# A change to a kernel

A Trainium2 kernel in raw Bass. Each change is traced through the code before it is run; then its result is given, and at the end why.

## The inputs

From the reference program:

~~~python
D_MODEL = 1024
BATCH = 1
SEQ = 512
DEPTH = 2
GRID_W = 64
Q_BLOCK = 128
N_BRANCHES = 4
BRANCH_WIDTH = 256
A_Q_HEADS = 4
A_KV_HEADS = 2
A_HEAD_DIM = 64
ROPE_THETA = 10000.0
SSM_HEADS = 4
SSM_HEAD_DIM = 64
SSM_GROUPS = 2
SSM_STATE = 128
SSM_CONV = 5
SSM_CHUNK = 128
DIFF_HEADS = 4
DIFF_QK_DIM = 32
DIFF_V_DIM = 64
REL_BUCKETS = 32
REL_MAX_DIST = 128
SGU_GROUPS = 4
SGU_GROUP_DIM = 64
SGU_CHUNK = 128
N_EXPERTS = 16
EC_CAPACITY = 2
D_FF_EXPERT = 1024
PLE_DIM = 256
EPS = 1e-6
IN_SIZES = (
    A_Q_HEADS * A_HEAD_DIM, A_KV_HEADS * A_HEAD_DIM, A_KV_HEADS * A_HEAD_DIM,
    SSM_HEADS * SSM_HEAD_DIM, SSM_HEADS * SSM_HEAD_DIM,
    SSM_GROUPS * SSM_STATE, SSM_GROUPS * SSM_STATE, SSM_HEADS, SSM_HEADS,
    DIFF_HEADS * 2 * DIFF_QK_DIM, DIFF_HEADS * 2 * DIFF_QK_DIM, DIFF_HEADS * DIFF_V_DIM,
    2 * SGU_GROUPS * SGU_GROUP_DIM,
)
IN_WIDTH = sum(IN_SIZES)
CONV_CH = SSM_HEADS * SSM_HEAD_DIM + 2 * SSM_GROUPS * SSM_STATE
N_MIXERS = 2
def setup_inputs(seed=0):
    out = dict(first_inputs(seed))
    for name, value in second_inputs(seed + 1).items():
        if name != "x":
            out[name + "_2"] = value
    return out
def setup_inputs(seed=0):
    import zlib
    import numpy as np
    out = dict(_drawn_inputs(seed))
    spreads = {}
    factors = {'g_qnorm': 6.839, 'g_knorm': 6.635, 'd_skip': 2.954, 'g_ple': 3.607, 'ffn_conv_b_2': 2.77}
    for name, (base, spread) in spreads.items():
        noise = np.random.default_rng([zlib.crc32(name.encode()), seed]).standard_normal(out[name].shape)
        drawn = base * np.exp(spread * noise) if base else spread * noise
        out[name] = __import__('jax').numpy.asarray(drawn.astype(out[name].dtype))
    for name, factor in factors.items():
        out[name] = (out[name] * factor).astype(out[name].dtype)
    return out
~~~

## The kernel

This version passes the check below. Parts that the changes do not touch are left out, as marked.

~~~python
import math
from contextlib import ExitStack, contextmanager
import concourse.bass as bass
import numpy as np
from concourse import mybir
F32 = mybir.dt.float32
F32R = mybir.dt.float32r
ALU = mybir.AluOpType
ACT = mybir.ActivationFunctionType
AXX = mybir.AxisListType.X
P = 128
S = 512
D = 1024
TB = S // P
# ... lines 15 to 41 left out
    def inc(self):
        self.made += 1
        return self.sem, 1
# ... lines 45 to 47 left out
    def ge(self, n):
        return self.sem, self.base + n
    def own(self):
        return self.sem, self.made
class Order:
    def __init__(self, eng, done):
        self.eng, self.done = eng, done
    def __call__(self, ins):
        ins.then_inc(*self.done.inc())
        self.eng.wait_ge(self.done.sem, self.done.made)
class Signals:
# ... lines 59 to 68 left out
    def part(self):
# ... lines 70 to 85 left out
    def __init__(self, steps, n, act=None, dve=None):
        self.steps, self.n, self.act, self.dve, self.needs, self.step_needs = steps, n, act, dve, None, {}
class Ring:
    def __init__(self, v, ctx, size, raw_slots, at=None):
        nc, sig = v.nc, v.sig
# ... lines 91 to 113 left out
        for at, src in srcs:
# ... lines 115 to 117 left out
    def high(self, act, n):
# ... lines 119 to 125 left out
        act.activation(self.w_hi[n % 2][:, 0:e], self.raw[n % self.RAW][:, 0:e], ACT.Copy).then_inc(*self.hi_made.inc())
    def rest(self, dve, n):
# ... lines 128 to 132 left out
        dve.tensor_tensor(self.w_lo[n % 2][:, 0:e], self.raw[n % self.RAW][:, 0:e], self.w_hi[n % 2][:, 0:e].bitcast(F32),
                          ALU.subtract).then_inc(*self.lo_made.inc())
class Dense:
    def __init__(self, v, ctx, tiles, raw_slots=3, banks=None, at=None, ring=None, first_banks=()):
        self.v, self.tiles = v, tiles
        sig = v.sig
# ... lines 139 to 150 left out
        self.bank, self.before, last_in = [], [], {}
# ... lines 152 to 176 left out
    def run(self, pool=None, after_load=None, side=None, lead=None, tail=None, following=()):
        v, tiles, first, flat, ring, n0 = self.v, self.tiles, self.first, self.flat, self.ring, self.n0
        act_n, dve_n, count = self.act_n, self.dve_n, len(self.tiles)
        nc, sig = v.nc, v.sig
# ... lines 181 to 309 left out
        def first_tile_by_rows(pe, n):
# ... lines 311 to 322 left out
            for kt in range(KT):
                pe.wait_ge(*lead.lo_done.ge(kt + 1))
                for out, steps in groups:
                    st, mv, of_w = steps[kt]
                    ins = pe.matmul(out, st[not of_w], mv[of_w], start=False, stop=(kt == KT - 1))
                    if kt == KT - 1:
                        last.append(ins)
            for i, ins in enumerate(last):
                ins.then_inc(*summed.inc())
# ... lines 332 to 376 left out
        for k, bank in enumerate(self.bank):
            v.bank_taken[id(bank)] = [act_took.ge(act_n[k]), dve_took.ge(dve_n[k])]
        sig.stage_end()
class Norm:
    tile, raw, behind, low_weights_second = 0, False, 0, False
    def __init__(self, v, turn, gains, sq, dense=None, groups=None):
        def sig(name):
            return v.sig(f"{name}{turn}")
        self.v, self.gains, self.sq, self.bank = v, gains, sq, v.ps[7]
# ... lines 386 to 438 left out
    def low(self, dve):
        v = self.v
        for kt in range(KT):
            dve.wait_ge(*self.hi_done.ge(kt + 1))
            dve.tensor_tensor(v.h_lo[:, kt, :], v.h_plain[:, kt, :], v.h_hi[:, kt, :].bitcast(F32), ALU.subtract).then_inc(*self.lo_done.inc())
# ... lines 444 to 467 left out
    def act_main(self, act):
        v = self.v
        for kt in range(KT):
            act.wait_ge(*self.scaled.ge(kt + 1))
            act.activation(v.h_hi[:, kt, :], v.h_plain[:, kt, :], ACT.Copy).then_inc(*self.hi_done.inc())
# ... lines 473 to 475 left out
class RawNorm(Norm):
    raw = True
    def __init__(self, v, turn, gains, sq, dense, groups, at, rows_at, low_at=None):
# ... lines 479 to 491 left out
    def raw_high(self, act, kt):
        act.wait_ge(*self.added(kt))
        act.activation(self.raw_hi[:, kt, :], self.v.x[:, kt, :], ACT.Copy, scale=self.gains[:, kt:kt + 1]).then_inc(*self.raw_high_done.inc())
    def raw_rest(self, dve, kt):
        dve.wait_ge(*self.raw_high_to(kt + 1))
        dve.scalar_tensor_tensor(out=self.raw_lo[:, kt, :], in0=self.v.x[:, kt, :], scalar=self.gains[:, kt:kt + 1], in1=self.raw_hi[:, kt, :].bitcast(F32),
                                 op0=ALU.mult, op1=ALU.subtract).then_inc(*self.raw_rest_done.inc())
# ... lines 499 to 537 left out
    def act_main(self, act):
        act.wait_ge(*self.rows.ge(1))
        act.activation(self.rows_kept[:], self.bank[:], ACT.Copy).then_inc(*self.rows_copied.inc())
# ... lines 541 to 557 left out
class RouterNorm(Norm):
# ... lines 559 to 561 left out
    def gain_router(self, dve):
        v = self.v
        dve.tensor_tensor(v.w_router[:], v.w_router[:], self.gains.unsqueeze(2).to_broadcast([P, KT, 16]), ALU.mult).then_inc(*self.gained.inc())
# ... lines 565 to 589 left out
class StartNorm(Norm):
# ... lines 591 to 610 left out
    def act_main(self, act):
        v = self.v
        super().act_main(act)
        for i in range(2):
            act.activation(v.rel_wide[:, i * S:(i + 1) * S], v.ps[3 + i][:], ACT.Copy).then_inc(*v.sig("rel_copied").inc())
class DoubleNorm(Norm):
# ... lines 617 to 619 left out
    def part(self, pe, kt):
# ... lines 621 to 652 left out
    def pe_before_tile(self, pe):
        self.part(pe, KT - 1).then_inc(*self.summed.inc())
# ... lines 655 to 663 left out
class RawDoubleNorm(RawNorm, DoubleNorm):
# ... lines 665 to 683 left out
    def sums(self, pe):
        self.part(pe, KT - 2)
        self.part(pe, KT - 1).then_inc(*self.summed.inc())
# ... lines 687 to 691 left out
    nc, sig = v.nc, v.sig
# ... lines 693 to 722 left out
def copy_to(dst):
    return lambda act, ps: act.activation(dst, ps[:, 0:dst.shape[-1]], ACT.Copy)
# ... lines 725 to 737 left out
class SmallValues:
    def __init__(self, v, layer):
        self.v, self.layer = v, slice(layer, layer + 1)
# ... lines 741 to 750 left out
    def act(self, act):
        v, c, prods, exps = self.v, self.v.col, self.prods, self.exps
        act.wait_ge(*prods.ge(2))
        act.activation(v.small[:, 2:3], v.small[:, 0:1], ACT.Exp).then_inc(*exps.inc())
        act.activation(v.small[:, 3:4], v.small[:, 1:2], ACT.Exp).then_inc(*exps.inc())
        act.activation(v.expa[:], c("a_log"), ACT.Exp).then_inc(*exps.inc())
# ... lines 757 to 767 left out
        at = COLS["conv_w"][0]
        dve.tensor_scalar(v.conv_half[:], v.cols[:, at:at + 36], 0.5, None, ALU.mult)
    def dve_lambda(self, dve):
# ... lines 771 to 773 left out
        order(dve.tensor_tensor(v.small[:, 4:5], v.small[:, 3:4], v.small[:, 2:3], ALU.subtract))
        order(dve.tensor_tensor(v.neg_lam, v.small[:, 4:5], c("lam_init")[:, 0:1], ALU.subtract))
def start_stage(v, norm, x_loaded):
    nc, sig = v.nc, v.sig
    W, K = REL_W, 1024
    v.rel_scratch = nc.dram_tensor("rel_scratch", [4, P * W], F32, kind="Internal").ap()
    def place(name, shape, at):
        return nc.alloc_sbuf_tensor_at(name, shape, F32, offset=v.layer_base + at)
    v.rel_wide, onehot, table = place("rel_wide", [P, W], 84 * K), place("bucket_onehot", [32, W], 64 * K), place("rel_table", [32, P], 68 * K)
# ... lines 783 to 826 left out
class MixerWork:
# ... lines 828 to 832 left out
    def __init__(self, v):
        nc, sig = v.nc, v.sig
        K = 1024
        def place(name, shape, at, dt=F32):
            return nc.alloc_sbuf_tensor_at(v.name(name), shape, dt, offset=v.layer_base + at)
        self.v, self.sig = v, sig
        self.br_hi, self.br_lo = place("branch_hi", [P, 8, S], 0, F32R), place("branch_lo", [P, 8, S], 16 * K, F32R)
# ... lines 840 to 844 left out
        self.xbc, self.z = place("xbc", [P, 6, S + 4], xbc_at), place("z", [P, 2, S], z_at)
        self.acc = place("merged", [P, KT, S], acc_at)
        self.gate = [place(f"gate{i}", [P, S], gate_at + 2 * K * i) for i in range(3)]
        self.m_hi, self.m_lo = place("merged_hi", [P, KT, S], e_at, F32R), place("merged_lo", [P, KT, S], e_at + 16 * K, F32R)
        self.uv = place("uv", [P, 4, S], xbc_at)
        self.ws, self.bs = place("w_spatial_t", [P, 4, P], xbc_at + 8 * K), place("b_spatial", [P, 2, P], xbc_at + 10 * K)
        self.v_tok = place("v_tok", [P, TB, 256], z_at)
        self.rel = place("rel_bias", [P, 4, 896], acc_at)
        self.dval, self.dq = place("dval", [P, TB, 256], acc_at + 14 * K), place("dq", [P, 2, S], acc_at + 18 * K)
        self.dk, self.o_c = place("dk", [P, 2, S], 0), place("o_c", [P, 2, S], 16 * K)
        self.conv_acc = [place(f"conv_acc{i}", [P, S], 2 * K * i) for i in range(2)]
        self.q, self.kd, self.kf, self.val = (place("q", [P, 2, S], e_at), place("k_twice", [P, 2, S], e_at + 4 * K), place("k", [P, S], e_at + 8 * K),
                                              place("val", [P, TB, P], e_at + 10 * K))
        places = [[e_at + 12 * K + 8 * K * i + 2 * K * r for r in range(4)] for i in range(2)] + [[8 * K, 10 * K, 24 * K, 26 * K]]
        self.probs = [[place(f"probs{i}{r}", [P, S], at) for r, at in enumerate(row)] for i, row in enumerate(places)]
        self.turned = [place(f"probs_t{j}", [P, TB, P], e_at + 28 * K + 2 * K * j) for j in range(2)]
        self.nmax = [place(f"nmax{i}", [P, 4], e_at + 32 * K + 64 * i) for i in range(4)]
        self.total = [place(f"total{i}", [P, 8], e_at + 32 * K + 64 * i + 32) for i in range(4)]
        self.cos, self.sin = place("cos", [P, S], 20 * K), place("sin", [P, S], 22 * K)
# ... lines 864 to 870 stand in the diff
        at = e_at + 8 * K
# ... lines 872 to 878 stand in the diff
    def branch(self, n, i):
        return self.br_hi[:, 2 * n + i, :], self.br_lo[:, 2 * n + i, :]
    def order(self, eng, ins):
        s = self.sig("mixer_order")
        ins.then_inc(*s.inc())
        eng.wait_ge(s.sem, s.made)
    def pe_mid(self, pe, slot):
# ... lines 886 to 889 left out
    def pe(self, pe, slot):
# ... lines 891 to 922 left out
        if slot == 54:
            self.ssm_g(pe, 1)
        for j, at in enumerate(self.SSM):
            if slot == at + 6:
                self.ssm_products(pe, j)
                self.ssm_from_states(pe, j)
        for j, at in enumerate(self.SSM):
# ... lines 930 to 937 stand in the diff
        for kind, units in (("diff", self.DIFF), ("gqa", self.GQA)):
            for u, (_, _, _, second, _) in enumerate(units):
                if second == slot:
                    self.copy_turned(act, kind, u, 1)
    def act(self, act, slot):
        for k, at in enumerate(self.CONV_GATE):
            if slot == at:
# ... lines 945 to 980 left out
            self.diff_high(act)
        if slot == 25:
            self.dt_log(act)
        if slot == 44:
            self.ssm_x_copy(act)
        if slot == 46:
            self.ssm_b_copy(act)
            self.ssm_decays(act)
# ... lines 989 to 995 stand in the diff
        if slot == 68:
            self.roots(act, "y_norm", 1, 256, self.decay[0:1], (self.v.ps[4],))
        if slot == 70:
            self.y_high(act)
    def dve(self, dve, slot):
        if slot == 5:
            self.sgu_scale(dve)
        if slot == 7:
# ... lines 1004 to 1006 left out
        for u, (at, norm, _, _, _) in enumerate(self.DIFF):
            if at == slot:
                self.diff_maxima(dve, u)
        for u, (at, norm, _, _, _) in enumerate(self.DIFF):
            if norm == slot:
                self.diff_normalise(dve, u)
        for u, (at, norm, _, _, out) in enumerate(self.GQA):
# ... lines 1014 to 1033 left out
                self.convolve(dve, k)
        if slot == 24:
            self.diff_low(dve)
        if slot == 27:
            self.dt_end(dve)
        for j, at in enumerate(self.SSM):
            if slot == at + 6:
# ... lines 1041 to 1046 stand in the diff
        for j, at in enumerate(self.SSM):
            if slot == at:
                self.ssm_operands(dve, j)
        if slot == 69:
            self.y_scale(dve)
        if slot == 70:
            self.y_low(dve)
    def pool(self, pool):
        sig = self.sig
# ... lines 1056 to 1072 stand in the diff
            last = pe.matmul(self.v.ps[2][:], ones[:], self.pair_sq[i][:], start=(i == 0), stop=(i == n - 1))
        last.then_inc(*self.sig(name + "_summed").inc())
    def roots(self, act, name, n, width, tiles, banks):
        summed, logs, rstd = (self.sig(name + s) for s in ("_summed", "_logs", "_rstd"))
        for i in range(n):
            act.wait_ge(*summed.ge(i + 1))
            act.activation(tiles[i][:], banks[i][:], ACT.Ln, scale=1.0 / width, bias=self.v.eps[:, 0:1]).then_inc(*logs.inc())
        for i in range(n):
            act.wait_ge(*logs.ge(i + 1))
            act.activation(tiles[i][:], tiles[i][:], ACT.Exp, scale=-0.5).then_inc(*rstd.inc())
# ... lines 1083 to 1097 left out
    def sgu_copy(self, act):
        for i in range(2):
            act.wait_ge(*self.sig("sgu_turned").ge(i + 1))
            act.activation(self.v_tok[:, :, i * P:(i + 1) * P], self.v.ps[3 + i][:].rearrange("p (b c) -> p b c", b=TB), ACT.Copy).then_inc(*self.sig("sgu_copied").inc())
# ... lines 1102 to 1110 left out
    def sgu_gate(self, dve):
        for i in range(2):
            dve.wait_ge(*self.sig("sgu_mixed").ge(i + 1))
            o = self.uv[:, 2 + i, :]
            self.order(dve, dve.tensor_tensor(o.rearrange("p (b t) -> p b t", b=TB), self.v.ps[5 + i][:].rearrange("p (b t) -> p b t", b=TB),
                                              self.bs[:, i:i + 1, :].to_broadcast([P, TB, P]), ALU.add))
            dve.tensor_tensor(o, o, self.uv[:, i, :], ALU.mult).then_inc(*self.sig("sgu_gated").inc())
    def sgu_high(self, act):
        for i in range(2):
            act.wait_ge(*self.sig("sgu_gated").ge(i + 1))
            act.activation(self.branch(3, i)[0], self.uv[:, 2 + i, :], ACT.Copy).then_inc(*self.sig("sgu_hi").inc())
    def sgu_low(self, dve):
        for i in range(2):
            hi, lo = self.branch(3, i)
            dve.wait_ge(*self.sig("sgu_hi").ge(i + 1))
            dve.tensor_tensor(lo, self.uv[:, 2 + i, :], hi.bitcast(F32), ALU.subtract).then_inc(*self.sig("sgu_lo").inc())
    def diff_scores(self, pe, u):
        b, qb = divmod(u, TB)
# ... lines 1129 to 1133 left out
        for r in range(4):
            rows = slice(32 * r, 32 * r + 32)
            pe.matmul(self.v.ps[4 + r][:], self.dq[rows, b, qb * P:(qb + 1) * P], self.dk[rows, b, :], start=True, stop=True).then_inc(*self.sig("diff_scored").inc())
    def diff_maxima(self, dve, u):
        b, qb = divmod(u, TB)
# ... lines 1139 to 1147 left out
    def diff_exps(self, act, u):
        for r in range(4):
            p = self.probs[u % 3][r][:]
            act.wait_ge(*self.sig("diff_maxed").ge(4 * u + r + 1))
            act.activation(p, p, ACT.Exp, bias=self.nmax[u % 3][:, r:r + 1], scale=-1.0, accum_out=self.total[u % 3][:, r:r + 1]).then_inc(*self.sig("diff_exped").inc())
# ... lines 1153 to 1173 left out
    def copy_turned(self, act, kind, u, j):
# ... lines 1175 to 1177 left out
        act.activation(self.turned[j][:], self.v.ps[2][:].rearrange("p (k q) -> p k q", q=P), ACT.Copy).then_inc(*self.sig(kind + "_copied").inc())
# ... lines 1179 to 1184 left out
    def val_copy(self, act):
        act.wait_ge(*self.sig("val_turned").ge(1))
        act.activation(self.val[:], self.v.ps[2][:].rearrange("p (b c) -> p b c", b=TB), ACT.Copy).then_inc(*self.sig("val_copied").inc())
    def values(self, pe, kind, u, val):
        b, qb = divmod(u, TB)
# ... lines 1190 to 1204 left out
    def diff_take(self, act, b):
        act.wait_ge(*self.sig("diff_pv").ge(TB * (b + 1)))
        act.activation(self.o_c[:, b, :], self.v.ps[3][:], ACT.Copy).then_inc(*self.sig("diff_taken").inc())
# ... lines 1208 to 1222 left out
    def diff_high(self, act):
        for i in range(2):
            act.wait_ge(*self.sig("diff_scaled").ge(i + 1))
            act.activation(self.branch(2, i)[0], self.o_c[:, i, :], ACT.Copy).then_inc(*self.sig("diff_hi").inc())
    def diff_low(self, dve):
        for i in range(2):
            hi, lo = self.branch(2, i)
            dve.wait_ge(*self.sig("diff_hi").ge(i + 1))
            dve.tensor_tensor(lo, self.o_c[:, i, :], hi.bitcast(F32), ALU.subtract).then_inc(*self.sig("diff_lo").inc())
# ... lines 1232 to 1250 left out
    def rope(self, dve):
# ... lines 1252 to 1254 left out
        for i, x in enumerate(self.qk_blocks()):
# ... lines 1256 to 1259 left out
            ins = dve.tensor_tensor(x, a, b, ALU.add)
            ins.then_inc(*self.sig("roped").inc())
            dve.wait_ge(*self.sig("roped").ge(i + 1))
    def keys_twice(self, act):
        act.wait_ge(*self.sig("roped").ge(1))
        for g in range(2):
            for r in range(2):
                act.activation(self.kd[64 * r:64 * r + 64, g, :], self.kf[64 * g:64 * g + 64, :], ACT.Copy).then_inc(*self.sig("keys_twice").inc())
    def gqa_scores(self, pe, u):
        b, qb = divmod(u, TB)
# ... lines 1270 to 1276 left out
        for j in range(2):
            rows = slice(64 * j, 64 * j + 64)
# ... lines 1279 to 1285 left out
    def gqa_exps(self, act, u):
# ... lines 1287 to 1290 left out
        for j in range(2):
            act.wait_ge(*self.sig("gqa_maxed").ge(2 * u + j + 1))
            act.activation(self.probs_of("gqa", u, j)[:], self.v.ps[4 + 2 * (u % 2) + j][:], ACT.Exp, bias=self.nmax[u % 4][:, j:j + 1],
# ... lines 1294 to 1301 left out
    def gqa_high(self, act, b):
        act.wait_ge(*self.sig("gqa_pv").ge(TB * (b + 1)))
        act.wait_ge(*self.sig("conv_gated").ge(6))
        act.activation(self.branch(0, b)[0], self.v.ps[3][:], ACT.Copy).then_inc(*self.sig("gqa_hi").inc())
    def gqa_low(self, dve, b):
        hi, lo = self.branch(0, b)
        dve.wait_ge(*self.sig("gqa_hi").ge(b + 1))
        dve.tensor_tensor(lo, self.v.ps[3][:], hi.bitcast(F32), ALU.subtract).then_inc(*self.sig("gqa_taken").inc())
    def convolve(self, dve, k):
# ... lines 1311 to 1315 left out
        for j in range(1, 5):
            ins = dve.scalar_tensor_tensor(out=acc, in0=self.xbc[:, k, j:j + S], scalar=cw[:, 5 * k + j:5 * k + j + 1], in1=acc, op0=ALU.mult, op1=ALU.add)
            if j < 4:
                self.order(dve, ins)
        ins.then_inc(*self.sig("conv_done").inc())
# ... lines 1321 to 1327 left out
    def dt_start(self, dve):
        dve.wait_ge(*self.dense.group_done(11))
        self.order(dve, dve.tensor_tensor(self.u[:], self.u[:], self.v.col("dt_bias").unsqueeze(1).to_broadcast([P, TB, 8]), ALU.add))
        dve.scalar_tensor_tensor(out=self.r1[:], in0=self.u[:], scalar=-1.0, in1=self.u[:], op0=ALU.mult, op1=ALU.max).then_inc(*self.sig("dt_dve").inc())
    def dt_exp(self, act):
        act.wait_ge(*self.sig("dt_dve").ge(1))
        act.activation(self.e1[:], self.r1[:], ACT.Exp, scale=-1.0).then_inc(*self.sig("dt_act").inc())
# ... lines 1335 to 1340 left out
    def dt_end(self, dve):
        r1 = self.r1[:]
        dve.wait_ge(*self.sig("dt_act").ge(2))
        self.order(dve, dve.tensor_scalar(r1, r1, 1.0, 1e-30, ALU.subtract, ALU.max))
# ... lines 1345 to 1349 left out
        dve.scalar_tensor_tensor(out=self.dta[:], in0=self.dt[:], scalar=-1.0, in1=self.v.expa[:].unsqueeze(1).to_broadcast([P, TB, 8]),
                                 op0=ALU.mult, op1=ALU.mult).then_inc(*self.sig("dta_ready").inc())
# ... lines 1352 to 1362 left out
    def ssm_x_copy(self, act):
        act.wait_ge(*self.sig("gqa_taken").ge(2))
        for i in range(2):
            act.wait_ge(*self.sig("ssm_x_turned").ge(i + 1))
            act.activation(self.x_tok[:, :, i * P:(i + 1) * P], self.v.ps[4 + i][:].rearrange("p (b c) -> p b c", b=TB), ACT.Copy).then_inc(*self.sig("ssm_x_copied").inc())
# ... lines 1368 to 1372 left out
    def ssm_b_copy(self, act):
        for g in range(2):
            act.wait_ge(*self.sig("ssm_b_turned").ge(g + 1))
            act.activation(self.b_tok[:, :, g * P:(g + 1) * P], self.v.ps[6 + g][:].rearrange("p (b c) -> p b c", b=TB), ACT.Copy).then_inc(*self.sig("ssm_b_copied").inc())
    def ssm_g(self, pe, g):
# ... lines 1378 to 1381 left out
        for b in range(TB):
            t = slice(b * P, (b + 1) * P)
            last = pe.matmul(self.v.ps[2][:, t], self.block(2 + g)[:, t], self.block(4 + g)[:, t], start=True, stop=True)
        last.then_inc(*self.sig("ssm_g").inc())
    def ssm_sums(self, pe):
        pe.wait_ge(*self.sig("dta_ready").ge(1))
        pe.wait_ge(*self.sig("ssm_tables").ge(16))
# ... lines 1389 to 1397 stand in the diff
        dve.wait_ge(*self.sig("ssm_g").ge(g + 1))
        if j >= 1:
            dve.wait_ge(*self.sig("weights_ready").ge(2 * j))
        dve.tensor_tensor(self.gm[:].rearrange("p (b l) -> p b l", b=TB), self.v.ps[2][:].rearrange("p (b l) -> p b l", b=TB),
                          self.v.tri[:, d:d + 1, :].to_broadcast([P, TB, P]), ALU.mult).then_inc(*self.sig("g_masked").inc())
        dve.wait_ge(*self.sig("ssm_x_copied").ge(2))
        dve.wait_ge(*self.sig("decays_ready").ge(1))
        if j >= 2:
            dve.wait_ge(*self.sig("y_summed").ge(j - 1))
        at = 4 * d + 2 * g
        x_dt = self.x_dt[j % 2][:].rearrange("p b (h q) -> p b h q", h=2)
        self.order(dve, dve.tensor_tensor(x_dt, self.x_tok[:, :, g * P:(g + 1) * P].rearrange("p b (h q) -> p b h q", h=2),
                                          self.dt[:, :, at:at + 2].unsqueeze(3).to_broadcast([P, TB, 2, 64]), ALU.mult))
        if j >= 1:
            dve.wait_ge(*self.sig("states_summed").ge(j))
        to_end = self.decays[:, 16 * d:16 * d + 16].rearrange("p (b h) -> p b h", b=TB)[:, :, 2 * g:2 * g + 2]
# ... lines 1414 to 1449 stand in the diff
        if j >= 1:
            pe.wait_ge(*self.sig("states_ready").ge(j))
        for m, b in enumerate(self.chunks(d)):
            last = pe.matmul(self.v.ps[7][:, m * P:(m + 1) * P], self.b_tok[:, b, g * P:(g + 1) * P], self.x_end[:, b, :], start=True, stop=True)
        last.then_inc(*self.sig("states_summed").inc())
    def ssm_carry(self, dve, j):
        g, d = divmod(j, 2)
# ... lines 1457 to 1461 left out
        for m in (1, 2):
            for i in range(2):
                at = 32 + self.chunks(d)[m] * 8 + 4 * d + 2 * g + i
                q = slice(i * 64, i * 64 + 64)
                ins = dve.scalar_tensor_tensor(out=prev[:, m, q], in0=prev[:, m - 1, q], scalar=self.decays[:, at:at + 1],
                                               in1=src[:, m * P + i * 64:m * P + i * 64 + 64], op0=ALU.mult, op1=ALU.add)
                if m == 1 or i == 0:
                    self.order(dve, ins)
        ins.then_inc(*self.sig("states_ready").inc())
    def ssm_weigh(self, dve, j):
        for i in range(2):
            dve.wait_ge(*self.sig("decay_exp").ge(2 * j + i + 1))
            dve.tensor_tensor(self.decay[i][:], self.decay[i][:], self.gm[:], ALU.mult).then_inc(*self.sig("weights_ready").inc())
    def ssm_products(self, pe, j):
        g, d = divmod(j, 2)
        pe.wait_ge(*self.sig("weights_ready").ge(2 * j + 2))
        if j == 0:
            pe.wait_ge(*self.sig("decays_ready").ge(1))
        if j == 2:
            pe.wait_ge(*self.sig("y_finished").ge(1))
        for b in range(TB):
            for i in range(2):
                last = pe.matmul(self.v.ps[3][64 * i:64 * i + 64, b * P:(b + 1) * P], self.x_dt[j % 2][:, b, 64 * i:64 * i + 64],
                                 self.decay[i][:, b * P:(b + 1) * P], start=(d == 0 and b == 0), stop=(d == 1 and b == TB - 1))
        last.then_inc(*self.sig("y_summed").inc())
    def ssm_from_states(self, pe, j):
        g, d = divmod(j, 2)
# ... lines 1489 to 1493 left out
        for m, b in enumerate(self.chunks(d)):
            t = slice((b + 1 - 2 * d) * P, (b + 2 - 2 * d) * P)
            last = pe.matmul(self.v.ps[6][:, t], self.prev[:, m, :], self.block(4 + g)[:, t], start=True, stop=True)
        last.then_inc(*self.sig("y_off_summed").inc())
    def ssm_off(self, dve, j):
        g, d = divmod(j, 2)
        lo, hi = (P, S) if d == 0 else (0, S - P)
        off = self.from_start[d][:, lo:hi]
# ... lines 1502 to 1507 left out
        dve.wait_ge(*self.sig("y_summed").ge(j + 1))
        self.order(dve, dve.scalar_tensor_tensor(out=y[:], in0=self.block(g), scalar=self.v.col("d_skip")[:, g:g + 1], in1=self.v.ps[3][:], op0=ALU.mult, op1=ALU.add))
        dve.wait_ge(*self.sig("y_off_ready").ge(j + 1))
        self.order(dve, dve.tensor_tensor(y[:, P:S], y[:, P:S], self.from_start[0][:, P:S], ALU.add))
        self.order(dve, dve.tensor_tensor(y[:, 0:S - P], y[:, 0:S - P], self.from_start[1][:, 0:S - P], ALU.add))
        dve.scalar_tensor_tensor(out=y[:], in0=y[:], scalar=0.5, in1=self.z[:, g, :], op0=ALU.mult, op1=ALU.mult).then_inc(*self.sig("y_finished").inc())
    def y_square(self, act):
        act.wait_ge(*self.sig("y_finished").ge(2))
        act.wait_ge(*self.sig("y_summed").ge(4))
        for g in range(2):
            act.activation(self.decay[g][:], self.y[g][:], ACT.Square).then_inc(*self.sig("y_squared").inc())
    def y_squares(self, pe):
        pe.wait_ge(*self.sig("y_squared").ge(2))
        for g in range(2):
            last = pe.matmul(self.v.ps[4][:], self.v.ones[:], self.decay[g][:], start=(g == 0), stop=(g == 1))
        last.then_inc(*self.sig("y_norm_summed").inc())
    def y_scale(self, dve):
        dve.wait_ge(*self.sig("y_norm_rstd").ge(1))
        for g in range(2):
            dve.scalar_tensor_tensor(out=self.y[g][:], in0=self.y[g][:], scalar=self.v.col("g_ssm")[:, g:g + 1], in1=self.decay[0][:],
                                     op0=ALU.mult, op1=ALU.mult).then_inc(*self.sig("y_scaled").inc())
    def y_high(self, act):
        for g in range(2):
            act.wait_ge(*self.sig("y_scaled").ge(g + 1))
            act.activation(self.branch(1, g)[0], self.y[g][:], ACT.Copy).then_inc(*self.sig("y_hi").inc())
    def y_low(self, dve):
        for g in range(2):
            hi, lo = self.branch(1, g)
            dve.wait_ge(*self.sig("y_hi").ge(g + 1))
            dve.tensor_tensor(lo, self.y[g][:], hi.bitcast(F32), ALU.subtract).then_inc(*self.sig("y_lo").inc())
# ... lines 1538 to 1540 left out
def mixer(v, lead, turn):
    nc, sig, layer = v.nc, v.sig, v.layer
# ... lines 1543 to 1549 left out
    def scaled_query(b):
        return lambda act, ps: act.activation(m.dq[:, b, :], ps[:], ACT.Copy, scale=32.0 ** -0.5)
    def channel_to(k):
        def take(act, ps):
            if k == 0:
                act.wait_ge(*sig("sgu_lo").ge(2))
            return act.activation(m.xbc[:, k, 2:S + 2], ps[:], ACT.Copy)
# ... lines 1557 to 1565 left out
    def diff_values_and_step(tb):
        def take(act, ps):
            act.activation(m.u[:, tb, :], ps[:, 256:264], ACT.Copy)
            return act.activation(m.dval[:, tb, :], ps[:, 0:256], ACT.Copy)
# ... lines 1570 to 1581 left out
    def merge(i, n, blk):
        def take(dve, ps):
# ... lines 1584 to 1591 left out
            return dve.scalar_tensor_tensor(out=m.m_lo[:, blk, :], in0=acc, scalar=0.5, in1=m.m_hi[:, blk, :].bitcast(F32), op0=ALU.mult, op1=ALU.subtract)
# ... lines 1593 to 1606 left out
    def side_loads(sp, n):
        if n == 2 and v.layer.start == 0:
            v.small_values.load(sp)
            sp.wait_ge(*sig("rel_copied").ge(2))
            for h in range(4):
                dst = v.rel_scratch[h:h + 1, :].rearrange("a (p r w) -> (a p) r w", r=4, w=REL_W)
                sp.dma_start(dst, v.rel_wide[32 * h:32 * h + 32, :].unsqueeze(1).to_broadcast([32, 4, REL_W])).then_inc(*v.rel_stored.dma())
# ... lines 1614 to 1616 left out
        if n == 3:
# ... lines 1618 to 1623 left out
            sp.dma_start(m.strict[:], v.io["c_strict"]).then_inc(*sig("ssm_tables").dma())
# ... lines 1625 to 1643 left out
    after = RouterNorm(v, turn, v.gain("g_moe"), v.h_plain, dense, range(len(dense.flat) - KT, len(dense.flat)))
# ... lines 1645 to 1651 left out
class PleProducts:
# ... lines 1653 to 1682 left out
    def keep(self, act, kt):
# ... lines 1684 to 1686 left out
        act.activation(self.kept[:, kt, :], self.banks[kt][:], ACT.Copy).then_inc(*self.copied.inc())
# ... lines 1688 to 1697 left out
    K = 1024
# ... lines 1699 to 1701 left out
class ExpertLoads:
# ... lines 1703 to 1718 left out
    def here(self, g):
        s = self.landing(g)
        return s.sem, s.base + 16 * ((g - 1) // self.RING + 1 if g else 1)
def moe(v, loads, norm, products, small):
    nc, sig = v.nc, v.sig
# ... lines 1724 to 1732 left out
    with ctx:
# ... lines 1734 to 1794 left out
        def vector_router(dve):
# ... lines 1796 to 1803 left out
            dve.tensor_tensor(lg[:], lg[:], few[:, 0, :].unsqueeze(2).to_broadcast([P, TB, NE]), ALU.add).then_inc(*shifted.inc())
# ... lines 1805 to 1807 left out
            dve.tensor_tensor(aff[:], aff[:], few[:, 2, :].unsqueeze(2).to_broadcast([P, TB, NE]), ALU.mult).then_inc(*normed.inc())
# ... lines 1809 to 1836 left out
        def vector_pair(dve, i):
# ... lines 1838 to 1849 left out
            for h in range(2):
                dve.wait_ge(*(at(front, i, 3) if h == 0 else at(used, i, NT)))
                ps, part = v.ps[6 + h][:].rearrange("p (k s) -> p k s", s=P), slice(4 * h, 4 * h + 4)
                dve.tensor_scalar(ye_hi[:, part, :], ps, weight[i % 2][:], None, ALU.mult).then_inc(y_high.sem, 1)
                dve.wait_ge(*at(y_high, i, h + 1))
                dve.scalar_tensor_tensor(out=ye_lo[:, part, :], in0=ps, scalar=weight[i % 2][:], in1=ye_hi[:, part, :].bitcast(F32),
                                         op0=ALU.mult, op1=ALU.subtract).then_inc(y_ready.sem, 1)
        def scalar_router(act):
# ... lines 1858 to 1862 left out
            act.activation(aff[:], lg[:], ACT.Exp).then_inc(*exped.inc())
            act.wait_ge(*turned.ge(1))
            act.activation(aff_t[0], v.ps[5][0:NE, :], ACT.Copy).then_inc(*t_copied.inc())
# ... lines 1866 to 1868 left out
            for n in range(8):
                h, tb = divmod(n, TB)
                act.wait_ge(*x_turned.ge(n + 1))
                act.activation(in_blocks(xs[:, tb, h * S:(h + 1) * S]), apart(x_bank(n)), ACT.Copy, scale=v.rstd[:, tb:tb + 1]).then_inc(*xs_ready.inc())
# ... lines 1873 to 1878 left out
        def scalar_pick_scatter(act, i):
            act.wait_ge(*at(oh_turned, i, 1))
            act.activation(onehot_t[i % 2][:], v.ps[4][:], ACT.Copy).then_inc(oh_t_ready.sem, 1)
        def scalar_turned(act, i, h):
            act.wait_ge(*at(h_turned, i, h + 1))
            act.activation(hid_t[:, h * 4:(h + 1) * 4, :], v.ps[2 * h][:].rearrange("p (k s) -> p k s", s=P), ACT.Copy).then_inc(h_taken.sem, 1)
# ... lines 1885 to 1940 left out
        def tensor_weights(pe, i, m, kh, lhs, banks):
# ... lines 1942 to 1949 left out
            if m == 1 and kh == 1:
                for q in quarters:
                    pe.wait_ge(*loads.here(i * NT + 4 * m + q))
# ... lines 1953 to 1957 left out
            else:
                for q in quarters:
                    pe.wait_ge(*loads.here(i * NT + 4 * m + q))
# ... lines 1961 to 2043 left out
        K = 1024
# ... lines 2045 to 2096 left out
def ple(v, lead, turn, following, next_norm):
    nc, sig, layer = v.nc, v.sig, v.layer
    def place(name, shape, at):
        return nc.alloc_sbuf_tensor_at(v.name(name), shape, F32, offset=v.layer_base + at * 1024)
# ... lines 2101 to 2116 left out
    after = next_norm(sq, dense, range(KT))
# ... lines 2118 to 2125 left out
def ffn(v, layer, lead, following, next_norm):
    nc, sig = v.nc, v.sig
    FB = 22
# ... lines 2129 to 2131 left out
    with ExitStack() as ctx:
# ... lines 2133 to 2139 left out
        steps = FB // 2
# ... lines 2141 to 2150 left out
        for s in range(steps):
# ... lines 2152 to 2168 left out
            def pre_act(act, s=s, i=i):
# ... lines 2170 to 2172 left out
                for b in range(2):
                    act.activation(y_hi[i][b][:], vacc[i][b][:], ACT.Copy).then_inc(*hi_done.inc())
            def pre_dve(dve, s=s, i=i):
                for b in range(2):
                    dve.wait_ge(*hi_done.ge(2 * s + b + 1))
                    dve.tensor_tensor(y_lo[i][b][:], vacc[i][b][:], y_hi[i][b][:].bitcast(F32), ALU.subtract).then_inc(*lo_done.inc())
# ... lines 2179 to 2202 left out
        after = next_norm(v.h_plain, dense, range(len(dense.flat) - KT, len(dense.flat)))
        dense.run(lead=lead, tail=after, following=following)
        return after
class ForgettingAttention:
    def __init__(self, v, ctx, dense_done):
        nc, sig = v.nc, v.sig
# ... lines 2209 to 2283 left out
    def exps(self, act, u):
        keys = (self.units[u][2] + 1) * P
        for j in range(2):
            p = self.probs[u % 3][j][:, 0:keys]
            act.wait_ge(*self.maxed.ge(2 * u + j + 1))
            act.activation(p, p, ACT.Exp, bias=self.nmax[u % 3][:, j:j + 1], scale=-1.0, accum_out=self.total[u % 3][:, j:j + 1]).then_inc(*self.exped.inc())
# ... lines 2290 to 2306 left out
    def copies(self, act, u):
# ... lines 2308 to 2310 left out
        for j in range(2):
            act.wait_ge(*self.probs_turned.ge(2 * u + j + 1))
            act.activation(self.turned[u % 2][j][:, 0:nk, :], self.t_ps[j][:, 0:nk * P].rearrange("p (k q) -> p k q", q=P), ACT.Copy).then_inc(*self.copied.inc())
# ... lines 2314 to 2326 left out
    def take_high(self, act, u):
        act.wait_ge(*self.pv_done.ge(u + 1))
        act.activation(self.o_hi[:, u // 4, :], self.o_ps[:], ACT.Copy).then_inc(*self.hi_taken.inc())
    def take_low(self, dve, u):
        n = u // 4
        dve.wait_ge(*self.hi_taken.ge(n + 1))
        dve.tensor_tensor(self.o_lo[:, n, :], self.o_ps[:], self.o_hi[:, n, :].bitcast(F32), ALU.subtract).then_inc(*self.lo_taken.inc())
def fox_first(v):
    return [[(0, w_rows(v.io["att_w_in_2"][0], at, 256))] for at in (D, 0)]
def fox(v, lead, following, next_norm):
    nc, sig = v.nc, v.sig
# ... lines 2338 to 2341 left out
    with ExitStack() as ctx:
# ... lines 2343 to 2362 left out
        def forget_sums(dve):
# ... lines 2364 to 2369 left out
            dve.tensor_tensor_scan(t[1][:], t[2][:], v.ones[0:H, 0:1].to_broadcast([H, S]), 0.0, ALU.add, ALU.mult).then_inc(*rows_ready.inc())
        def forget_logs(act):
            act.wait_ge(*f_dve.ge(1))
            act.activation(t[1][:], t[1][:], ACT.Exp, scale=-1.0).then_inc(*f_act.inc())
            act.wait_ge(*f_act.ge(1))
            act.activation(t[2][:], t[1][:], ACT.Ln, bias=v.ones[0:H, 0:1]).then_inc(*f_act.inc())
        def constants_r(act):
            act.activation(a.ident_r[:], v.ident[:], ACT.Copy).then_inc(*constants.inc())
            act.activation(a.mask_r[:], v.mask[:], ACT.Copy).then_inc(*constants.inc())
# ... lines 2379 to 2395 left out
        def forget_rows(sp, n):
# ... lines 2397 to 2401 left out
            if n >= 4 and (n - 4) % 3 == 0 and g < 4:
                if g >= 2:
                    sp.wait_ge(*a.maxed.ge(16 * (g - 1)))
                for i in range(4):
                    h = 4 * g + i
                    sp.dma_start(a.rows[g % 2][:, i, :], scratch[h:h + 1, :].to_broadcast([P, S])).then_inc(*a.rows_in.dma())
        dense = Dense(v, None, tiles, banks=v.ps[0:3], ring=v.ring, first_banks=v.ps[3:5])
        after = next_norm(v.h_plain, dense, range(len(dense.flat) - KT, len(dense.flat)))
        dense.run(after_load=forget_rows, side=a, lead=lead, tail=after, following=following)
        return after
class GatedRecurrence:
    C, NCH = 64, 8
    def __init__(self, v, ctx, dense_done):
        nc, sig = v.nc, v.sig
# ... lines 2416 to 2428 left out
        self.decay, self.lb, self.gain = sb("chunk_decays", [P, 2, self.NCH]), sb("lower_bound", [P, 4, 8]), sb("gain_half", [P, 8])
# ... lines 2430 to 2439 left out
    def steps(self, slot):
# ... lines 2441 to 2497 left out
    def sums(self, dve, g):
        for i in range(2):
# ... lines 2500 to 2506 left out
            dve.tensor_tensor(self.eend[i][:].rearrange("p (n c) -> p n c", c=self.C), bv[:, :, self.C - 1:self.C].to_broadcast([P, self.NCH, self.C]),
                              bv, ALU.subtract).then_inc(*self.b_ok.inc())
            self.order(dve, dve.tensor_scalar(self.f[:, i, :], self.f[:, i, :], -1.0, 1.0, ALU.mult, ALU.add))
    def exps(self, act, g):
        for i in range(2):
# ... lines 2512 to 2515 left out
            act.activation(self.eb[i][:], self.b_sum[:, i, :], ACT.Exp).then_inc(*self.e_ok.inc())
            act.activation(self.enb[i][:], self.b_sum[:, i, :], ACT.Exp, scale=-1.0).then_inc(*self.e_ok.inc())
            act.activation(self.eend[i][:], self.eend[i][:], ACT.Exp).then_inc(*self.e_ok.inc())
# ... lines 2519 to 2526 left out
    def order(self, dve, ins):
        ins.then_inc(*self.order_sig.inc())
# ... lines 2529 to 2545 left out
    def copy_k_state(self, act, h):
# ... lines 2547 to 2549 left out
        act.activation(self.ks_t[h % 2][:], self.kt_ps[:].rearrange("p (b d) -> p b d", b=TB), ACT.Copy).then_inc(*self.ktc_ok.inc())
    def mask(self, dve, h):
# ... lines 2552 to 2554 left out
        dve.tensor_tensor(self.masked[h % 2][:], self.a_ps[:].rearrange("p (b c) -> p b c", b=TB),
                          self.v.chunk_tri[:].unsqueeze(1).to_broadcast([P, TB, P]), ALU.mult).then_inc(*self.m_ok.inc())
# ... lines 2557 to 2568 left out
    def states(self, dve, h):
# ... lines 2570 to 2575 left out
        for n in range(1, self.NCH - 1):
            ins = dve.scalar_tensor_tensor(out=st[:, n + 1, :], in0=st[:, n, :], scalar=self.decay[:, i, n:n + 1],
# ... lines 2578 to 2580 left out
        ins.then_inc(*self.st_ok.inc())
# ... lines 2582 to 2594 left out
    def take_out(self, act, h):
# ... lines 2596 to 2600 left out
        act.activation(self.o[:, i, :], self.o_ps[:], ACT.Copy).then_inc(*self.oc_ok.inc())
# ... lines 2602 to 2604 left out
    def roots(self, act, g):
# ... lines 2606 to 2608 left out
        for h in (2 * g, 2 * g + 1):
            act.wait_ge(*self.ln_ok.ge(h + 1))
            act.activation(self.rs[h % 2][:], self.rs[h % 2][:], ACT.Exp, scale=-0.5).then_inc(*self.rstd_ok.inc())
# ... lines 2612 to 2617 left out
    def take_high(self, act, h):
        act.wait_ge(*self.scaled.ge(h + 1))
        act.activation(self.o_hi[:, h, :], self.o[:, h % 2, :], ACT.Copy).then_inc(*self.hi_taken.inc())
    def take_low(self, dve, h):
        dve.wait_ge(*self.hi_taken.ge(h + 1))
        dve.tensor_tensor(self.o_lo[:, h, :], self.o[:, h % 2, :], self.o_hi[:, h, :].bitcast(F32), ALU.subtract).then_inc(*self.lo_taken.inc())
def hgrn_first(v):
    return [[(0, w_rows(v.io["hgrn_w_in_2"][0], at, 256))] for at in (0, D)]
def hgrn(v, lead, following, next_norm):
    nc, sig = v.nc, v.sig
    w, w_out = v.io["hgrn_w_in_2"][0], v.io["hgrn_w_out_2"][0]
    c = v.col2
    with ExitStack() as ctx:
# ... lines 2631 to 2633 left out
        def bounds_act(act):
            act.wait_ge(*lbs.ge(1))
            act.activation(lb[:, 0, :], lb[:, 0, :], ACT.Exp).then_inc(*exps.inc())
            act.activation(lb[:, 1, :], lb[:, 1, :], ACT.Exp).then_inc(*exps.inc())
        def bounds_dve(dve):
            v.order(dve.tensor_tensor(lb[:, 2, :], c("lb0"), c("lb1"), ALU.max))
            v.order(dve.tensor_tensor(lb[:, 0, :], c("lb0"), lb[:, 2, :], ALU.subtract))
            dve.tensor_tensor(lb[:, 1, :], c("lb1"), lb[:, 2, :], ALU.subtract).then_inc(*lbs.inc())
# ... lines 2642 to 2677 left out
        after = next_norm(v.h_plain, dense, range(len(dense.flat) - KT, len(dense.flat)))
# ... lines 2679 to 2690 left out
        v.sig = Signals(nc, ctx)
        def sb(n, shape, dt=F32):
            return ctx.enter_context(nc.sbuf_tensor(n, shape, dt))
        v.ps = [ctx.enter_context(nc.psum_tensor(f"bank{i}", [P, S], F32)) for i in range(8)]
# ... lines 2695 to 2704 left out
        v.tri = sb("triangles", [P, 2, P])
# ... lines 2706 to 2776 left out
def shape_constants():
# ... lines 2778 to 2794 left out
    half, j = (i % 64) // 32, i % 16
# ... lines 2796 to 2822 left out
        at, wd = COLS[n]
# ... lines 2824 to 2844 left out
        at, wd = COLS2[n]
# ... lines 2846 to 2866 left out
~~~

## The check

Each version is built for the chip and then run in the instruction-level simulator with its race detector on. The run must end, and the outputs must be finite and agree with the reference within bounds. A version can fail by a data race, a semaphore race, a deadlock, NaN or inf, wrong values, a read of memory that it has not written, or a refusal by the build. The simulator fills memory that was never written with NaN and refuses most reads of bytes that still belong to an earlier tile.

## Change 1, to the kernel above

~~~diff
--- before.py
+++ after.py
@@ -864,7 +864,7 @@
         self.strict = place("strict_triangles", [P, 2, P], 4 * K)
         self.u, self.e1, self.l1, self.r1, self.dt, self.dta = (place(n, [P, TB, 8], 5 * K + 128 * i) for i, n in enumerate(
             ("dt_raw", "dt_exp", "dt_log", "dt_rest", "dt", "dta")))
-        self.decays = place("ssm_decays", [P, 64], 5 * K + 768)
+        self.decays, self.cum = place("ssm_decays", [P, 64], 5 * K + 768), place("ssm_log_decays", [P, 2, TB, 4], 5 * K + 128)
         self.sq = [place("squares0", [P, S], 6 * K), place("squares1", [P, S], z_at), place("squares2", [P, S], z_at + 2 * K)]
         self.pair_sq = [self.sq[0], self.kf]
         self.x_tok, self.b_tok = place("x_tok", [P, TB, 256], e_at), place("b_tok", [P, TB, 256], e_at + 4 * K)
@@ -872,7 +872,6 @@
         self.x_dt = [place(f"x_dt{i}", [P, TB, P], at + 2 * K * i) for i in range(2)]
         self.x_end, self.gm = place("x_end", [P, TB, P], at + 4 * K), place("g_masked", [P, S], at + 6 * K)
         self.from_start = [place(f"from_start{i}", [P, S], at + 8 * K + 2 * K * i) for i in range(2)]
-        self.steps = [place(f"decay_steps{i}", [P, TB, P], at + 12 * K + 2 * K * i) for i in range(2)]
         self.decay = [place(f"decay{i}", [P, S], at + 16 * K + 2 * K * i) for i in range(2)]
         self.y = [place(f"y{g}", [P, S], at + 20 * K + 2 * K * g) for g in range(2)]
         self.prev = place("prev_state", [P, 3, P], 6 * K)
@@ -930,8 +929,6 @@
             if slot == at + 2:
                 self.ssm_rows(pe, j)
                 self.ssm_states(pe, j)
-            if slot == at + 3:
-                self.ssm_start_rows(pe, j)
         if slot == 68:
             self.y_squares(pe)
     def act_mid(self, act, slot):
@@ -989,7 +986,6 @@
         for j, at in enumerate(self.SSM):
             if slot == at + 2:
                 self.ssm_exps(act, j)
-            if slot == at + 3:
                 self.ssm_start_exp(act, j)
         if slot == 67:
             self.y_square(act)
@@ -1041,6 +1037,7 @@
                 self.ssm_off(dve, j)
         for j, at in enumerate(self.SSM):
             if slot == at + 2:
+                self.ssm_exponents(dve, j)
                 self.ssm_carry(dve, j)
             if slot == at + 4:
                 self.ssm_weigh(dve, j)
@@ -1056,17 +1053,6 @@
         pool.wait_ge(*sig("sgu_lo").ge(2))
         pool.memset(self.xbc[:, :, 0:2], 0.0).then_inc(*sig("pads_zeroed").inc())
         pool.memset(self.xbc[:, :, S + 2:S + 4], 0.0).then_inc(*sig("pads_zeroed").inc())
-        pool.wait_ge(*sig("ssm_tables").ge(16))
-        pool.wait_ge(*sig("dta_ready").ge(1))
-        pool.wait_ge(*sig("ssm_x_copied").ge(2))
-        for j in range(4):
-            g, d = divmod(j, 2)
-            for i in range(2):
-                if j >= 1:
-                    pool.wait_ge(*sig("decay_rows").ge(2 * j - 1 + i))
-                at = 4 * d + 2 * g + i
-                pool.tensor_tensor(self.steps[i][:], self.strict[:, d:d + 1, :].to_broadcast([P, TB, P]),
-                                   self.dta[:, :, at:at + 1].to_broadcast([P, TB, P]), ALU.mult).then_inc(*sig("decay_steps_ready").inc())
     def sum_squares(self, pe, name, n, ones):
         pe.wait_ge(*self.sig(name + "_squared").ge(n))
         for i in range(n):
@@ -1389,9 +1375,11 @@
         pe.wait_ge(*self.sig("gqa_taken").ge(2))
         for d in range(2):
             pe.matmul(self.v.ps[3][:, 16 * d:16 + 16 * d], self.strict[:, d, :], self.dta[:, :, 4 * d:4 * d + 4], start=True, stop=True)
+            pe.matmul(self.v.ps[3][:, 64 + 16 * d:80 + 16 * d], self.v.tri[:, d, :], self.dta[:, :, 4 * d:4 * d + 4], start=True, stop=True)
         pe.matmul(self.v.ps[3][:, 32:64], self.v.ones[:], self.dta[:], start=True, stop=True).then_inc(*self.sig("decay_sums").inc())
     def ssm_decays(self, act):
         act.wait_ge(*self.sig("decay_sums").ge(1))
+        act.activation(self.cum[:].rearrange("p d b h -> p (d b h)"), self.v.ps[3][:, 64:96], ACT.Copy)
         act.activation(self.decays[:], self.v.ps[3][:, 0:64], ACT.Exp).then_inc(*self.sig("decays_ready").inc())
     def ssm_operands(self, dve, j):
         g, d = divmod(j, 2)
@@ -1414,36 +1402,39 @@
         dve.tensor_tensor(self.x_end[:].rearrange("p b (h q) -> p b h q", h=2), x_dt, to_end.unsqueeze(3).to_broadcast([P, TB, 2, 64]),
                           ALU.mult).then_inc(*self.sig("x_end_ready").inc())
     def ssm_rows(self, pe, j):
-        d = j % 2
+        g, d = divmod(j, 2)
         if j == 0:
             pe.wait_ge(*self.sig("ssm_b_copied").ge(2))
         else:
             pe.wait_ge(*self.sig("start_exp").ge(j))
         for i in range(2):
-            pe.wait_ge(*self.sig("decay_steps_ready").ge(2 * j + i + 1))
+            at = 4 * d + 2 * g + i
             for b in range(TB):
-                last = pe.matmul(self.v.ps[4 + i][:, b * P:(b + 1) * P], self.steps[i][:, b, :], self.v.tri[:, d, :], start=True, stop=True)
+                last = pe.matmul(self.v.ps[4 + i][:, b * P:(b + 1) * P], self.dta[:, b, at:at + 1].to_broadcast([P, P]), self.v.tri[:, d, :], start=True, stop=True)
             last.then_inc(*self.sig("decay_rows").inc())
+    def ssm_exponents(self, dve, j):
+        g, d = divmod(j, 2)
+        dve.wait_ge(*self.sig("decays_ready").ge(1))
+        if j >= 1:
+            dve.wait_ge(*self.sig("y_summed").ge(j))
+        for i in range(2):
+            dve.wait_ge(*self.sig("decay_rows").ge(2 * j + i + 1))
+            for b in range(TB):
+                part, here = slice(b * P, (b + 1) * P), self.cum[:, d, b, 2 * g + i:2 * g + i + 1]
+                ins = dve.tensor_scalar(self.decay[i][:, part], self.v.ps[4 + i][:, part], here, here, ALU.min, ALU.subtract)
+            ins.then_inc(*self.sig("exponents_ready").inc())
     def ssm_exps(self, act, j):
-        if j >= 1:
-            act.wait_ge(*self.sig("y_summed").ge(j))
         for i in range(2):
-            act.wait_ge(*self.sig("decay_rows").ge(2 * j + i + 1))
-            act.activation(self.decay[i][:], self.v.ps[4 + i][:], ACT.Exp).then_inc(*self.sig("decay_exp").inc())
-    def ssm_start_rows(self, pe, j):
-        g, d = divmod(j, 2)
-        pe.wait_ge(*self.sig("decay_exp").ge(2 * j + 1))
-        for b in range(TB):
-            for i in range(2):
-                at = 4 * d + 2 * g + i
-                last = pe.matmul(self.v.ps[4][64 * i:64 * i + 64, b * P:(b + 1) * P], self.dta[:, b, at:at + 1].to_broadcast([P, 64]), self.v.tri[:, d, :],
-                                 start=True, stop=True)
-        last.then_inc(*self.sig("start_rows").inc())
+            act.wait_ge(*self.sig("exponents_ready").ge(2 * j + i + 1))
+            act.activation(self.decay[i][:], self.decay[i][:], ACT.Exp).then_inc(*self.sig("decay_exp").inc())
     def ssm_start_exp(self, act, j):
-        act.wait_ge(*self.sig("start_rows").ge(j + 1))
+        act.wait_ge(*self.sig("exponents_ready").ge(2 * j + 2))
         if j >= 2:
             act.wait_ge(*self.sig("y_finished").ge(1))
-        act.activation(self.from_start[j % 2][:], self.v.ps[4][:], ACT.Exp).then_inc(*self.sig("start_exp").inc())
+        for i in range(2):
+            half = slice(64 * i, 64 * i + 64)
+            ins = act.activation(self.from_start[j % 2][half, :], self.v.ps[4 + i][half, :], ACT.Exp)
+        ins.then_inc(*self.sig("start_exp").inc())
     def ssm_states(self, pe, j):
         g, d = divmod(j, 2)
         pe.wait_ge(*self.sig("x_end_ready").ge(j + 1))
~~~

### Trace

1. The diff by hunk:
   - Hunk 1 adds `self.cum`, `[P, 2, TB, 4]` F32, at 5K+128.
   - Hunk 2 removes the two `steps` tiles.
   - Hunks 3 and 4 drop `ssm_start_rows` on PE and move `ssm_start_exp` from at+3 to at+2 on ACT.
   - Hunk 5 adds `ssm_exponents` on DVE at at+2, before `ssm_carry`.
   - Hunk 6 removes the Pool products and their four kinds of wait.
   - Hunk 7 adds two matmuls into bank 3, columns 64:96, and an ACT copy to `cum`.
   - Hunk 8 rebuilds the rows in banks 4 and 5, writes exponents into `decay[i]` from DVE with `exponents_ready`, exponentiates in place, and reads `from_start` from half of each bank.

2. Does `cum` damage a neighbour? Its size is 2·4·4·4 = 128 bytes, so it spans 5K+128 to 5K+256. That is exactly `e1`; `u` ends at 5K+128 and `l1` starts at 5K+256. `e1` is written by `dt_exp`. The logarithm and `dt_end` precede `dta_ready`; PE waits for `dta_ready` in `ssm_sums`, then ACT waits for `decay_sums` before writing `cum`. Both ACT and DVE uses of `e1` up to `dta_ready` are therefore ordered. Branch 1 high covers 4K to 8K and later overwrites `cum`, but `y_high` waits for `y_scaled`, which DVE increments after all its `cum` reads. This closes.

3. Bank 3 columns. For d=0 the new matmul writes 64:80, for d=1 it writes 80:96. Strict sums occupy 0:32 and totals 32:64. Each is a single matmul with `start=True`; the Trainium skill's PSUM page says such a start clears bits and not data, so earlier columns stay readable. The final matmul increments `decay_sums`, and that page also says matmuls complete in program order. The copy covers exactly 64:96.

4. The `cum` copy has no increment. It is followed on ACT by the `decays` activation, which increments `decays_ready`. The ACT queue is strict FIFO by the Trainium skill's PSUM page, and the passing `diff_values_and_step` leaves its `m.u` write to the following activation in the same form. DVE waits for `decays_ready` before reading `cum`. `ssm_products(0)` also waits for it before overwriting bank 3, and the copy precedes that increment.

5. Index check. Moving operand `self.dta[:, :, 4*d:4*d+4]` yields columns b·4+h. `self.cum[:, d, b, 2 * g + i]` picks head 4d+2g+i. For j=0, i=0: head 0, `at`=0. For j=2 (g=1,d=0), i=1: `cum` h=3, `at`=3. For j=3 (g=1,d=1), i=1: h=3, `at`=7. All agree.

6. Is the algebra equal? Before, bank 4+i held, for row m and column l, the sum over k of strict[k,m]·dta[k]·tri[k,l]. Now every row holds C(l), the sum of tri[k,l]·dta[k], and `cum` in row m holds C(m). With strict complementary to tri, the old value is C(l)−C(m) on the live side and 0 on the other. `dta` is made with scalar −1.0 times dt times an exponential, so it is not positive and C falls along the scan. On the live side min picks C(l), giving C(l)−C(m). On the other side C(l)≥C(m), min picks C(m), giving 0. d=1 mirrors this. Exponents are never above 0. The cancellation is in fp32 and costs only rounding of C.

7. Does `from_start` keep its value? The removed matmul gave partitions 64i to 64i+63 the row C(l) of head i. The new rows hold C(l) in all 128 partitions of bank 4+i, and the activation reads `half` into the same `half`. Equal.

8. Operand legality. `tensor_scalar` has one PSUM tensor input and two `[P, 1]` F32 scalars of one dtype, which the Trainium skill's VectorE page permits. The stationary operand is a step-0 broadcast `[P, P]` of F32; the old code broadcast to 64 columns likewise. The moving `tri` is 128 wide.

9. Bank 4 and 5 conflicts. For j=0 PE writes bank 4, increments `decay_rows` to 1, then writes bank 5 while DVE reads bank 4: separate banks. DVE reads bank 5 after 2. ACT reads these banks only after `exponents_ready` reaches 2j+2, so DVE and ACT never meet there. PE at j=1 waits for `start_exp` 1, at j=3 for 3, after both ACT halves, since the second carries the increment. Before j=0, `ssm_b_copied` 2 follows the x copies on ACT.

10. Who touches `decay[i]`? First write: offsets e_at+24K and 26K, earlier `probs[1][2]` and `[3]`. DVE waits for `decays_ready` (after the ACT exps) and `decay_rows` (after PE's transposes). At j=1 DVE waits for `y_summed` 1, at j=3 for 3, so PE has finished reading. ACT waits for `exponents_ready` 2j+i+1 and writes in place; `ssm_weigh` waits for `decay_exp`. The increment is on b=3, behind the other blocks in DVE's FIFO.

11. Removed waits. Pool's `ssm_tables` and `dta_ready` waits exist on PE in `ssm_sums`. Its `ssm_x_copied` wait guarded the removed tiles. The early `tri` load wait is in left-out lines.

12. Could the moved waits form a cycle? `ssm_operands(j)` already needs `weights_ready` 2j, so weigh j−1 at SSM[j−1]+4 must precede it and units are at least 4 slots apart. At closest, SSM[j]+2 = SSM[j−1]+6. In that slot PE issues `ssm_products(j-1)` before `ssm_rows(j)`, and DVE runs `ssm_off(j-1)` before `ssm_exponents(j)`. The products need only weights made at +4, so `y_summed` j arrives.

13. ACT at j=2 now waits for `y_finished` 1 after issuing both exps. `decay_exp` is already on its way, so `ssm_weigh` does not depend on that wait. Finishing g=0 needs unit 1's sums and `start_exp` 2, both earlier. The wait also protects `from_start[0]` and, at j=3, `from_start[1]`. No cycle shows.

14. Weighing: the riskiest new access is DVE's write to `decay[i]` while PE may still read the previous unit. `dve.wait_ge(*self.sig("y_summed").ge(j))` closes it. Values match algebraically, the overlay is exact, and no printed line leaves a fault. Left-out waits for `tri` and for the call site of the finish leave a small doubt. The forecast is a pass.

Verdict before the run: it passes the check (chance of passing: 88 in 100).

### Result

The version passed the check. It also gave the right result on a Trainium2 chip.

## Why change 1 passed

A near version failed with a data race:

~~~text
PsumBankConflict: PSUM bank conflict (core 0): Activation READ(bank4) and the earlier DVE READ(bank4) both use PSUM bank 4, partitions 0-31, and nothing orders them: the earlier instruction is DVE instruction #323 and engine Activation is only synchronized with DVE instructions through #313.
[cut]
~~~

From that version to this one:

~~~diff
--- before.py
+++ after.py
@@ -986,6 +986,6 @@
         for j, at in enumerate(self.SSM):
             if slot == at + 2:
+                self.ssm_exps(act, j)
                 self.ssm_start_exp(act, j)
-                self.ssm_exps(act, j)
         if slot == 67:
             self.y_square(act)
@@ -1408,5 +1408,4 @@
         else:
             pe.wait_ge(*self.sig("start_exp").ge(j))
-            pe.wait_ge(*self.sig("exponents_ready").ge(2 * j))
         for i in range(2):
             at = 4 * d + 2 * g + i
@@ -1430,5 +1429,5 @@
             act.activation(self.decay[i][:], self.decay[i][:], ACT.Exp).then_inc(*self.sig("decay_exp").inc())
     def ssm_start_exp(self, act, j):
-        act.wait_ge(*self.sig("decay_rows").ge(2 * j + 2))
+        act.wait_ge(*self.sig("exponents_ready").ge(2 * j + 2))
         if j >= 2:
             act.wait_ge(*self.sig("y_finished").ge(1))
~~~

The easiest place to break is banks 4 and 5, which now have two readers per unit: DVE in `ssm_exponents` and ACT in `ssm_start_exp`. The Trainium skill's PSUM page counts reads by two engines on one bank and quadrant as a collision, even at disjoint bytes. The deciding wait is the one for `exponents_ready` 2j+2, which ACT makes in `ssm_exps` at i=1 and again in `ssm_start_exp` with `act.wait_ge(*self.sig("exponents_ready").ge(2 * j + 2))`. The count reaches 2j+2 only when the last DVE instruction of i=1 has finished, behind all four of i=0, so ACT reads after DVE is done with both banks.

The near version waited there for `decay_rows` 2j+2, a PE count that releases DVE and ACT together, and it issued `ssm_start_exp` before `ssm_exps`, so no earlier ACT wait covered DVE. Its message names exactly this: an Activation read of bank 4 against DVE instruction #323, with ACT synchronized only through #313.

The near version also made PE wait for `exponents_ready` 2j before new rows. Here `start_exp` j carries that: ACT increments it after its own wait for 2(j-1)+2 = 2j, so the rows of unit j cannot overwrite banks that DVE still reads.

The trace in hindsight. The forecast was right, and step 9 decided it: ACT reads banks 4 and 5 only after `exponents_ready` reaches 2j+2, and PE is held through `start_exp`. Its counts recompute: `decay_rows` 1 and 2 for j=0, `start_exp` 1 and 3 for j=1 and 3.

Step 1's "four kinds of wait" is right: the removed Pool lines hold waits on `ssm_tables`, `dta_ready`, `ssm_x_copied` and `decay_rows`. Step 12 is false where it says that the products need only weights: `ssm_products` also waits for `decays_ready` 1 at j=0 and for `y_finished` 1 at j=2. Its conclusion stands, since the run ended without a deadlock.

Step 14 ranked the `decay[i]` write as riskiest, while the near version shows the bank reads were. Step 11 and the doubt about `tri` and the finish rested on left-out lines; the clean run settles them for the checker, and the chip gave the right result.

To carry over. When a change gives one bank and quadrant of PSUM a second reading engine, check that the later reader is ordered after the earlier reader's completion, not only after the matmul that filled the bank, and that the next PE write there is held behind both.
